# A change to a kernel

A Trainium2 kernel in raw Bass. Each change is traced through the code before it is run; then its result is given, and at the end why.

## The inputs

From the reference program:

~~~python
D_MODEL = 2048
BATCH = 1
SEQ = 256
DEPTH = 2
N_MIXERS = 4
WIDTH = D_MODEL
EPS = 1e-6
CONV_WIDTH = 31
HG_HEAD_DIM = 128
HG_HEADS = WIDTH // HG_HEAD_DIM
HG_CHUNK = 64
DA_HEAD_DIM = 128
DA_HEADS = WIDTH // (2 * DA_HEAD_DIM)
DA_V_DIM = 2 * DA_HEAD_DIM
ROPE_THETA = 500000.0
ROPE_DIM = DA_HEAD_DIM // 4
Q_BLOCK = 128
FN_GROUPS = 8
FN_GROUP_DIM = WIDTH // FN_GROUPS
N_CONV = len(range(0, DEPTH, N_MIXERS))
N_HGRN = len(range(1, DEPTH, N_MIXERS))
N_DIFF = len(range(2, DEPTH, N_MIXERS))
N_FNET = len(range(3, DEPTH, N_MIXERS))
DEPTH_2 = 1
NUM_MIXERS = 2
ATT_HEAD_DIM = 64
ATT_Q_HEADS = D_MODEL // ATT_HEAD_DIM
ATT_KV_HEADS = ATT_Q_HEADS // 8
ATT_GROUP = ATT_Q_HEADS // ATT_KV_HEADS
WINDOW = 128
ATT_BLOCK = WINDOW
ROPE_THETA_2 = 10000.0
QKV_WIDTH = (ATT_Q_HEADS + 2 * ATT_KV_HEADS) * ATT_HEAD_DIM
SSM_D_INNER = 2 * D_MODEL
SSM_HEAD_DIM = 64
SSM_HEADS = SSM_D_INNER // SSM_HEAD_DIM
SSM_GROUPS = 8
SSM_HEADS_PER_GROUP = SSM_HEADS // SSM_GROUPS
def setup_inputs(seed=0):
    out = dict(first_inputs(seed))
    for name, value in second_inputs(seed + 1).items():
        if name != "x":
            out[name + "_2"] = value
    return out
def setup_inputs(seed=0):
    import zlib
    import numpy as np
    out = dict(_drawn_inputs(seed))
    spreads = {}
    factors = {'conv_norm': 3.629,
     'conv_dw_b': 2.884,
     'conv_ln_g': 4.503,
     'conv_ln_b': 5.29,
     'hgrn_o_norm': 5.939,
     'mixer_norm_2': 8.0,
     'ffn_norm_2': 6.002,
     'attn_q_norm_2': 8.0,
     'attn_k_norm_2': 8.0,
     'attn_sinks_2': 41.104}
    for name, (base, spread) in spreads.items():
        noise = np.random.default_rng([zlib.crc32(name.encode()), seed]).standard_normal(out[name].shape)
        drawn = base * np.exp(spread * noise) if base else spread * noise
        out[name] = jnp.asarray(drawn.astype(out[name].dtype))
    for name, factor in factors.items():
        out[name] = (out[name] * factor).astype(out[name].dtype)
    return out
~~~

## The kernel

This version passes the check below. Parts that the changes do not touch are left out, as marked.

~~~python
from contextlib import ExitStack
import numpy as np
import concourse.bass as bass
from concourse import mybir
F32 = mybir.dt.float32
F32R = mybir.dt.float32r
I32 = mybir.dt.int32
ACT = mybir.ActivationFunctionType
ALU = mybir.AluOpType
AX = mybir.AxisListType
P = 128
D = 2048
S = 256
TB = S // P
# ... lines 15 to 19 left out
EPS = 1e-6
# ... lines 21 to 26 left out
HD = 64
QH = D // HD
KVH = QH // 8
# ... lines 30 to 43 left out
def low_by_pool(ph, n):
    i = n - ph["kv_q"].chunk0 if isinstance(n, int) else -1
    return 24 <= i < 50 and i % 8 < 2
class Phase:
    def __init__(self, iters, per_iter, chunk0, pair0, uses0, chunks=CPG, lead=0):
        self.chunk0, self.pair0, self.uses0 = chunk0, pair0, uses0
# ... lines 50 to 56 left out
        self.chunk1 = chunk0 + iters * len(self.seq)
# ... lines 58 to 60 left out
    def base(self, j):
        return self.chunk0 + j * len(self.seq)
# ... lines 63 to 68 left out
def phases():
    out, chunk, pair, uses = {}, 0, 0, [0, 0]
    for name, iters, per, more in (
            ("conv_ab", 4, 2, {}), ("conv_z", 1, 4, {}), ("conv_out", 1, 4, {}), ("hgrn", 4, 4, {}),
            ("hgrn_z", 1, 4, {}), ("hgrn_out", 1, 4, {}), ("kv_q", 1, 5, {}), ("att_out", 1, 4, {"lead": 2}),
# ... lines 74 to 83 left out
    def put(self, tick, step):
        self.setdefault(tick, []).append(step)
        return self
# ... lines 87 to 92 left out
def build(nc, t, out):
    ph = phases()
    ctx = ExitStack()
    with ctx:
        def sb(stack, name, shape, dt=F32):
            return stack.enter_context(nc.sbuf_tensor(name, shape, dt))
        def sem(name):
            return ctx.enter_context(nc.semaphore(name))
# ... lines 101 to 103 left out
        x = sb(ctx, "x", [P, TB, D])
        h_hi = sb(ctx, "h_hi", [P, KT, S], F32R)
        h_lo = sb(ctx, "h_lo", [P, KT, S], F32R)
        fg = sb(ctx, "fg", [P, TB, GC])
        ident = sb(ctx, "ident", [P, P])
        feat = sb(ctx, "feat", [P, KT, ROWS])
        eps = sb(ctx, "eps", [P, 2])
        ssq = sb(ctx, "ssq", [P, TB, 4])
        rms = sb(ctx, "rms", [P, 2, TB])
        rs = sb(ctx, "rs", [P, 4, TB])
# ... lines 114 to 121 left out
        inv_freq = sb(mix, "inv_freq", [P, HD // 2])
        onorm = sb(mix, "onorm", [P, P])
        qkn = sb(mix, "qkn", [P, 2, HD])
        sinks = sb(mix, "sinks", [P, QH])
        posi = sb(mix, "posi", [P, TB], I32)
        lbt = sb(mix, "lbt", [P, 2, 2, KT])
        lbj = sb(mix, "lbj", [P, 2, 2, HPG])
        cs = sb(mix, "cs", [P, 2, TB, HD // 2])
        sb(mix, "align_low", [P, 40])
        conv_s = ExitStack()
        y_lo = sb(conv_s, "y_lo", [P, KT, S], F32R)
        vpad = sb(conv_s, "vpad", [P, KT, VP])
        cy = sb(conv_s, "cy", [P, KT, S])
        szt = sb(conv_s, "szt", [P, KT, S])
        atok = sb(conv_s, "atok", [P, TB, GC])
        sg = sb(conv_s, "sg", [P, TB, GC])
        xT = szt
        sq = sb(conv_s, "sq", [P, TB, GC])
        ln_std = sb(conv_s, "ln_std", [P, S])
        ln_rstd = sb(conv_s, "ln_rstd", [P, S])
        conv_s.close()
        hs = ExitStack()
        o_all = sb(hs, "o_all", [P, 4, TB, GC])
        qtok = sb(hs, "qtok", [P, TB, GC])
        aftok = sb(hs, "aftok", [P, TB, GC])
        abtok = sb(hs, "abtok", [P, TB, GC])
        vtok = sb(hs, "vtok", [P, TB, GC])
        sz = sb(hs, "sz", [P, TB, GC])
        qT = sb(hs, "qT", [P, HPG, S])
        kf = sb(hs, "kf", [P, HPG, S])
        kb = sb(hs, "kb", [P, HPG, S])
        Bc = sb(hs, "Bc", [P, HPG, S])
        Xc = sb(hs, "Xc", [P, HPG, S])
        E = sb(hs, "E", [P, 2, 2, HPG, S])
        ST = sb(hs, "ST", [P, 2, HPG, 2, P])
        SB = sb(hs, "SB", [P, HPG, 2, P // 2])
        back = sb(hs, "back", [P, 2, HPG])
        ssh = sb(hs, "ssh", [P, 3, 2 * HPG])
        powers = sb(hs, "powers", [P, 2 * HPG])
        gate_rows = (qtok, aftok, abtok, sz)
        hs.close()
        yl2 = ExitStack()
        hy_lo = sb(yl2, "hy_lo", [P, KT, S], F32R)
        apad = sb(yl2, "apad", [P, 5, TB, GC])
        kvtok = sb(yl2, "kvtok", [P, TB, GC])
        aq = sb(yl2, "aq", [P, TB, GC])
        asq = apad[:, 0, :, :]
        ar = apad[:, 1, :, :]
        kdup = apad[:, 3, :, :].rearrange("p a (b c d) -> p a b c d", b=KVH, c=2)
        kT = sb(yl2, "kT", [P, KVH, S])
        aqT = sb(yl2, "aqT", [P, 4, S])
        sm = sb(yl2, "sm", [P, 9, 4 * P])
        PT = sb(yl2, "PT", [P, 4, 3 * P])
        rot = sb(yl2, "rot", [P, 2, 4, TB, HD // 2])
# ... lines 176 to 181 stand in the diff
        f_lo = sb(ctx, "f_lo", [P, FKT, S], F32R)
        acc = ctx.enter_context(nc.psum_tensor("acc", [P, 2, TB, GC], F32))
        T = ctx.enter_context(nc.psum_tensor("T", [P, 4, 512], F32))
        T01 = T[:, 0:2, :]
        T23 = T[:, 2:4, :]
        def gate_banks(k):
            return T01 if k % 2 else T23
        raw_in = [sem(f"raw_in{s}") for s in range(SLOTS)]
        hi_ready, split_ready, chunk_used = sem("hi_ready"), sem("split_ready"), sem("chunk_used")
        pair_free = [sem("pair_free0"), sem("pair_free1")]
        small_in, table_in, x_in = sem("small_in"), sem("table_in"), [sem(f"x_in{k}") for k in range(4)]
        const_ready, feat_in, xT_in = sem("const_ready"), sem("feat_in"), [sem(f"xT_in{k}") for k in range(4)]
        norm0_in = sem("norm0_in")
        powers_in = sem("powers_in")
        lb_diff, lb_ready = sem("lb_diff"), sem("lb_ready")
        x_done = sem("x_done")
        n_sq, n_ms, n_std, n_rstd, n_T, n_hi, n_lo = (sem(f"norm_{s}") for s in ("sq", "ms", "std", "rstd", "T", "hi", "lo"))
        c_a, c_sg, c_v, c_T, c_pad, c_tap = (sem(f"conv_{s}") for s in ("a", "sg", "v", "T", "pad", "tap"))
        c_msum, c_mcopy, c_vcopy, c_vfold = (sem(f"ln_{s}") for s in ("msum", "mcopy", "vcopy", "vfold"))
        c_z, c_zT, c_zc, c_mean, c_d, c_sq, c_var, c_std, c_n, c_act, c_g, c_hi, c_lo = (
            sem(f"ln_{s}") for s in ("z", "zT", "zc", "mean", "d", "sq", "var", "std", "n", "act", "g", "hi", "lo"))
        g_raw, g_T, g_act, g_lb, g_D, g_E, g_G, g_mm, g_S = (
            sem(f"hgrn_{s}") for s in ("raw", "T", "act", "lb", "D", "E", "G", "mm", "S"))
        g_sb = sem("hgrn_blocks")
        g_av, g_o, g_ss, g_std, g_on, g_zr, g_z, g_y, g_yT, g_hi, g_lo = (
            sem(f"hgrn_{s}") for s in ("av", "o", "ss", "std", "on", "zr", "z", "y", "yT", "yhi", "ylo"))
        a_cs, a_ang, a_ev, a_sq, a_ss, a_std, a_rp, a_T, a_cp = (
            sem(f"att_{s}") for s in ("cs", "ang", "ev", "sq", "ss", "std", "rope", "T", "cp"))
        a_s, a_sm, a_m, a_p, a_inv, a_n, a_pt, a_ptc, a_o, a_hi, a_lo = (
            sem(f"att_{s}") for s in ("s", "sm", "m", "p", "inv", "n", "pt", "ptc", "o", "yhi", "ylo"))
        def probabilities(h):
            return sm[:, h, P:2 * P], sm[:, h, 2 * P:4 * P]
        def with_sink(h):
            s = sm[:, :, :].rearrange("p a b -> p (a b)")
            return s[:, 4 * P * h + P - 1:4 * P * h + 2 * P], s[:, 4 * P * h + 2 * P:4 * P * h + 4 * P + 1]
        f_g, f_y, f_T, f_h, f_l = (sem(f"ffn_{s}") for s in ("g", "y", "T", "hi", "lo"))
        out_ready, out_done, half_done = sem("out_ready"), sem("out_done"), sem("half_done")
        def rounded(ap):
            return ap.bitcast(F32)
        def flat(ap):
            return ap.rearrange("p a b -> p (a b)")
        def norm_of(s, kt):
            return feat[:, kt, R_NORM0 + s:R_NORM0 + s + 1] if s else norm0[:, kt:kt + 1]
        def group_columns(k):
            return slice(k * GC, (k + 1) * GC)
        def slots(base, i):
            return base + i, i % SLOTS, base * (16 // SLOTS) + 16 * (i // SLOTS + 1)
        block = ctx.enter_context(nc.Block())
        @block.sync
        def _(sp):
# ... lines 232 to 240 left out
            def stream(name, j, source, hooks=None):
                base = ph[name].base(j)
                for i, (k, c) in enumerate(ph[name].seq):
# ... lines 244 to 253 left out
                at = Hooks()
                if is_first(j):
                    for k in range(4):
                        at.put(k, lambda k=k: turned_in(k)).put(4 + k, lambda k=k: x_rows_in(k))
                    at.put(8, features_in).put(9, identity_in)
                stream("conv_ab", j, lambda k: (W, k * D + j * GC), at)
            ab(0)
            with sp.Fori(1, 4) as j:
                ab(j)
            stream("conv_z", 0, lambda k: (W, 2 * D + k * GC))
            stream("conv_out", 0, lambda k: (t["conv_w_out"][0], k * GC))
            with sp.Fori(0, 4) as j:
                stream("hgrn", j, lambda k: (t["hgrn_w_in"][0], k * D + j * GC))
            stream("hgrn_z", 0, lambda k: (t["hgrn_w_in"][0], 4 * D + k * GC))
            stream("hgrn_out", 0, lambda k: (t["hgrn_w_out"][0], k * GC))
            stream("kv_q", 0, lambda k: (t["attn_w_qkv_2"][0], (k - 1) * GC if k else D))
            stream("att_out", 0, lambda k: (t["attn_w_o_2"][0], k * GC))
            with sp.Fori(0, FJ) as j:
                stream("gate_up", j, lambda k: (t[("ffn_w_gate_2", "ffn_w_up_2")[k]][0], j * GC))
            stream("down", 0, lambda k: (t["ffn_w_down_2"][0], k * GC))
            rows = out.rearrange("a (b p) d -> p (a b) d", p=P)
            for k in range(3):
                sp.wait_ge(out_ready, k + 1)
                sp.dma_start(rows[:, :, group_columns(k)], x[:, :, group_columns(k)]).then_inc(out_done, 16)
            for tb in range(TB):
                sp.wait_ge(out_ready, 4 + tb)
                sp.dma_start(rows[:, tb, group_columns(3)], x[:, tb, group_columns(3)]).then_inc(out_done, 16)
            sp.wait_ge(out_done, 80)
        @block.gpsimd
        def _(pool):
            nc.gpsimd.memset(eps[:, 0:1], EPS).then_inc(const_ready, 1)
            nc.gpsimd.memset(eps[:, 1:2], LN_MIN).then_inc(const_ready, 1)
            nc.gpsimd.memset(ones[:, :], (QUARTER * D) ** -0.5).then_inc(const_ready, 1)
            nc.gpsimd.memset(vpad[:, :, :], 0.0).then_inc(const_ready, 1)
            def v_out(j):
                pool.wait_ge(c_a, j + 1)
                pool.wait_ge(c_sg, j + 1)
                nc.gpsimd.tensor_tensor(atok[:, :, :], atok[:, :, :], sg[:, :, :], ALU.mult).then_inc(c_v, 1)
            pool.wait_ge(split_ready, FIRST_LOWS)
            for n in range(FIRST_LOWS, ph["conv_out"].chunk0):
                pool.wait_ge(hi_ready, n + 1)
                slot = n % SLOTS
                nc.gpsimd.tensor_tensor(w_lo[:, slot, :, :], raw[:, slot, :, :], rounded(w_hi[:, slot, :, :]),
                                        ALU.subtract).then_inc(split_ready, 1)
                if n >= 32 and n % 16 == 2 and n < 80:
                    v_out(n // 16 - 1)
            nc.gpsimd.memset(powers[:, :], -0.5).then_inc(powers_in, 1)
            pool.wait_ge(powers_in, 1)
# ... lines 302 to 308 stand in the diff
                    nc.gpsimd.tensor_tensor(w_lo[:, n % SLOTS, :, :], raw[:, n % SLOTS, :, :], rounded(w_hi[:, n % SLOTS, :, :]),
                                            ALU.subtract).then_inc(split_ready, 1)
        @block.tensor
        def _(pe):
            def transposes(dst, src, done):
                for q in range(4):
                    for tb in range(TB):
                        at = (q % 2) * S + tb * P
                        last = nc.tensor.transpose(dst[:, q // 2, at:at + P], src[:, tb, q * P:(q + 1) * P], ident[:, :])
                last.then_inc(done, 1)
            def stream(name, j, hi, lo, hooks=None, need=None):
                p = ph[name]
                base = p.base(j)
                for i, (k, c) in enumerate(p.seq):
                    n, slot, _ = slots(base, i)
                    if need is not None and k == 0:
                        need(c)
                    if c == 0 and not (isinstance(p.use(j, k), int) and p.use(j, k) == 0):
                        pe.wait_ge(pair_free[p.pair(k)], 2 * p.use(j, k))
                    pe.wait_ge(split_ready, n + 1)
                    ends = name == "down" and i == len(p.seq) - 1
                    for kk, tb in ((0, 0), (1, 0), (0, 1), (1, 1)) if ends else ((0, 0), (0, 1), (1, 0), (1, 1)):
                        kt = c * CK + kk
                        o, a = acc[:, p.pair(k), tb, :], slice(tb * P, (tb + 1) * P)
                        nc.tensor.matmul(o, hi[:, kt, a], w_hi[:, slot, kk, :], start=kt == 0, stop=False)
                        nc.tensor.matmul(o, hi[:, kt, a], w_lo[:, slot, kk, :], start=False, stop=False)
                        last = nc.tensor.matmul(o, lo[:, kt, a], w_hi[:, slot, kk, :], start=False,
                                                stop=kt == p.chunks * CK - 1)
                        if ends and (kk, tb) == (1, 0):
                            last.then_inc(half_done, 1)
                        if (kk, tb) == (0, 1):
                            for f in (hooks or {}).get(i - 0.5, ()):
                                f()
                    last.then_inc(chunk_used, 1)
                    for f in (hooks or {}).get(i, ()):
                        f()
            def x_turn(s, k, free=None):
                pe.wait_ge(x_done, 4 * (s - 1) + k + 1)
                if k:
                    pe.wait_ge(n_lo, 4 * s + k)
                if free is not None:
                    pe.wait_ge(*free)
                transposes(T01, x[:, :, group_columns(k)], n_T)
            def x_turns(name, s, free):
                at = Hooks()
                for k in range(4):
                    at.put(ph[name].end(k) + 2 + 2 * late(name, k) // 3,
# ... lines 356 to 438 left out
            def av(j):
                pe.wait_ge(g_sb, j + 1)
                for h in range(HPG):
                    v = lambda s: vtok[:, s, h * P:(h + 1) * P]
                    for tb in range(TB):
# ... lines 444 to 475 left out
            def k_turn():
                pe.wait_ge(a_rp, 1)
                for h in range(KVH):
                    for tb in range(TB):
# ... lines 480 to 488 left out
            def scores(g, half):
# ... lines 490 to 494 left out
                for h in range(4 * half, 4 * half + 4, 2):
                    heads = [(a, slice(HD * (a % 2), HD * (a % 2) + HD)) for a in (h, h + 1)]
# ... lines 497 to 511 left out
            def mix_v(g, i):
                pe.wait_ge(a_ptc, 8 * g + 2 * i + 2)
                v = lambda tb: kvtok[:, tb, S + g * HD:S + (g + 1) * HD]
                for tb in range(TB):
                    for h in (2 * i, 2 * i + 1):
                        o = T[HD * (h % 2):HD * (h % 2) + HD, 2 + i // 2, (i % 2) * S + tb * P:(i % 2) * S + S]
# ... lines 518 to 528 left out
            stream("kv_q", 0, h_hi, h_lo, x_turns("hgrn_out", 2, None).later(32).with_(at), normed(2))
# ... lines 530 to 548 left out
        def _(act):
# ... lines 550 to 560 left out
            def stream(name, j, hooks=None):
                base = ph[name].base(j)
                for i in range(len(ph[name].seq)):
# ... lines 564 to 567 left out
                    A(w_hi[:, slot, :, :], raw[:, slot, :, :], ACT.Copy).then_inc(hi_ready, 1)
                    for f in (hooks or {}).get(i, ()):
                        f()
            def evacuate(name, j, k, norm, dst, func=ACT.Copy, done=None):
                act.wait_ge(n_rstd, norm + 1)
                act.wait_ge(chunk_used, ph[name].done(j, k))
                for tb in range(TB):
                    A(dst[:, tb, :], acc[:, ph[name].pair(k), tb, :], func, scale=rs[:, norm, tb:tb + 1]).then_inc(pair_free[ph[name].pair(k)], 1)
                nc.scalar.drain().then_inc(done, 1)
            def x_hi(s, k):
# ... lines 578 to 581 left out
                for q in range(4):
                    kt = 4 * k + q
                    src = xT[:, kt, :] if s == 0 else T[:, q // 2, (q % 2) * S:(q % 2 + 1) * S]
                    last = A(h_hi[:, kt, :], src, ACT.Copy, scale=norm_of(s, kt))
                last.then_inc(n_hi, 1)
            def x_squares(s, k):
# ... lines 588 to 592 left out
                for tb in range(TB):
                    last = A(fg[:, tb, :], x[:, tb, group_columns(k)], ACT.Square, accum_out=ssq[:, tb, k:k + 1])
                last.then_inc(n_sq, 1)
            def x_std(s):
                act.wait_ge(n_ms, s + 1)
                A(rms[:, 1, :], rms[:, 0, :], ACT.Sqrt, scale=1.0 / D, bias=eps[:, 0:1]).then_inc(n_std, 1)
            def x_norm(name, s):
                at = Hooks()
                for k in range(4):
                    e = ph[name].end(k)
                    at.put(e + 3, lambda k=k: x_squares(s, k)).put(e + 4 + late(name, k), lambda k=k: x_hi(s, k))
                return at.put(ph[name].end(3) + 5, lambda: x_std(s))
            act.wait_ge(const_ready, 2)
            A(rms[:, 1, 0:1], eps[:, 0:1], ACT.Sqrt)
            act.wait_ge(norm0_in, 16)
            def bounds_out():
                act.wait_ge(feat_in, 16)
                act.wait_ge(lb_diff, 2)
                for d in range(2):
                    A(lbt[:, d, 1, :], lbt[:, d, 0, :], ACT.Sigmoid, scale=-1.0)
# ... lines 613 to 652 left out
            def ln_square(q):
# ... lines 654 to 657 left out
                if q == 3:
                    A(ln_std[:, 0:1], eps[:, 0:1], ACT.Sqrt)
# ... lines 660 to 665 left out
            def ln_root():
                act.wait_ge(c_vfold, 1)
                A(ln_std[:, :], T[:, 2, 0:S], ACT.Sqrt, bias=eps[:, 0:1]).then_inc(c_std, 1)
            def ln_act(u):
                act.wait_ge(c_n, u + 1)
                for kt in (2 * u, 2 * u + 1):
                    last = A(cy[:, kt, :], cy[:, kt, :], ACT.Silu, scale=feat[:, kt, R_LNG:R_LNG + 1], bias=feat[:, kt, R_LNB:R_LNB + 1])
# ... lines 673 to 703 left out
            def gates(j, d):
# ... lines 705 to 710 left out
                A(flat((kf, kb)[d][:, :, :]), flat(a), ACT.Sigmoid, scale=-1.0).then_inc(g_act, 1)
            def ln_f(j, d):
# ... lines 713 to 715 left out
                for h in range(HPG):
                    last = A(s[:, h, :], s[:, h, :], ACT.Ln, scale=lbj[:, d, 1, h:h + 1], bias=lbj[:, d, 0, h:h + 1])
                last.then_inc(g_act, 1)
            def ln_k(j, d):
                act.wait_ge(g_G, 9 * j + 1)
                k = (kf, kb)[d]
                for h in range(HPG):
                    last = A(k[:, h, :], k[:, h, :], ACT.Ln, scale=lbj[:, d, 1, h:h + 1], bias=eps[:, 1:2])
                last.then_inc(g_act, 1)
            def cross_keys(j):
                act.wait_ge(g_D, 8 * j + 1)
                for h in range(HPG):
                    A(E[:, 0, 0, h, 0:P], kf[:, h, 0:P], ACT.Exp, bias=Bc[:, h, P - 1:P])
                    A(E[:, 0, 0, h, P:S], kb[:, h, P:S], ACT.Exp, bias=back[:, 1, h:h + 1])
            def cross_queries(j):
                for h in range(HPG):
                    A(E[:, 0, 1, h, 0:P], Xc[:, h, 0:P], ACT.Exp, scale=-1.0, bias=Xc[:, h, P:P + 1])
                    last = A(E[:, 0, 1, h, P:S], Bc[:, h, P:S], ACT.Exp, bias=back[:, 0, h:h + 1])
                last.then_inc(g_E, 1)
            def exp(j, s):
                act.wait_ge(g_D, 8 * j + s)
                e = E[:, (s + 1) % 2, :, :, :].rearrange("p a b c -> p (a b c)")
                A(e, e, ACT.Exp).then_inc(g_E, 1)
# ... lines 739 to 769 left out
            def process(j):
                at = Hooks().put(3, lambda: q_copy(j)).put(4, lambda: gates(j, 0)).put(5, lambda: gates(j, 1))
                for d in range(2):
                    at.put(6 + d, lambda d=d: ln_f(j, d)).put(8 + d, lambda d=d: ln_k(j, d))
                at.put(10, lambda: take(j, 0)).put(12, lambda: cross_keys(j)).put(13, lambda: cross_queries(j))
                for s in range(1, 9):
                    if s > 1:
                        at.put(14 if s == 2 else 11 + 2 * s, lambda s=s: exp(j, s))
                    if s < ACT_TAKES:
                        at.put(13 + 2 * s, lambda s=s: take(j, s))
                return at.put(29, lambda: blocks(j)).put(31, lambda: o_out(j))
            def rest(j):
                return Hooks() if isinstance(j, int) and j < 0 else process(j).later(32)
            def qaai(j):
                at = x_norm("conv_out", 1).later(32) if is_first(j) else Hooks().put(0, lambda: raw_out(j - 1, 3, vtok)).with_(process(j - 1)).with_(rest(j - 2))
                for k, dst in enumerate((qtok, aftok, abtok)):
                    at.put(8 * k + 10, lambda k=k, dst=dst: raw_out(j, k, dst))
                stream("hgrn", j, at)
            qaai(0)
            qaai(1)
            with act.Fori(2, 4) as j:
                qaai(j)
            def hz_out(k):
                act.wait_ge(g_T, 12)
                evacuate("hgrn_z", 0, k, 1, gate_rows[k], ACT.Silu if k == 3 else ACT.Copy, g_zr)
            def hz_silu(k):
                A(flat(gate_rows[k][:, :, :]), flat(gate_rows[k][:, :, :]), ACT.Silu).then_inc(g_z, 1)
            def hz_hi(k):
                act.wait_ge(g_yT, k + 1)
                for b in range(2):
                    A(flat(y_hi[:, 4 * k + 2 * b:4 * k + 2 * b + 2, :]), gate_banks(k)[:, b, :], ACT.Copy).then_inc(g_hi, 1)
            at = Hooks().put(0, lambda: raw_out(3, 3, vtok)).with_(process(3)).with_(rest(2))
            for k in range(4):
                at.put(8 * k + 10, lambda k=k: hz_out(k)).put(GATE_AT[k] + 3, lambda k=k: hz_hi(k))
                if k < 3:
                    at.put(28 + k, lambda k=k: hz_silu(k))
            stream("hgrn_z", 0, at)
            def sines():
                act.wait_ge(a_ang, 1)
                A(cs[:, 0, :, :].rearrange("p a b -> p (a b)"), ang[:, 0, :, :].rearrange("p a b -> p (a b)"), ACT.Sin)
                A(cs[:, 1, :, :].rearrange("p a b -> p (a b)"), ang[:, 1, :, :].rearrange("p a b -> p (a b)"), ACT.Sin).then_inc(a_cs, 1)
            stream("hgrn_out", 0, at.later(32).with_(x_norm("hgrn_out", 2)).put(16, sines))
            def q_out(g):
                if g >= 0:
                    act.wait_ge(a_rp, g + 1)
                src = kvtok if g < 0 else aq
                evacuate("kv_q", 0, g + 1, 2, src, ACT.Copy, a_ev)
                if g >= 0:
# ... lines 818 to 828 stand in the diff
                for b in range(2):
                    A(flat(dst[:, 2 * b:2 * b + 2, :]), T[:, b, :], ACT.Copy).then_inc(a_cp, 1)
            def exps(g, i):
                act.wait_ge(a_m, 2 * g + i // 2 + 1)
                for h in (2 * i, 2 * i + 1):
                    for tb, s in enumerate(with_sink(h)):
                        k = 8 * tb + h
                        A(s, s, ACT.Exp, bias=ast[:, 2, k:k + 1], accum_out=ast[:, 4, k:k + 1])
                nc.scalar.drain().then_inc(a_p, 1)
            def p_copy(g, i):
                for h in (2 * i, 2 * i + 1):
                    act.wait_ge(a_pt, 8 * g + h + 1)
                    if 4 * g + i >= 2:
                        act.wait_ge(a_o, 4 * g + i - 1)
                    A(PT[:, h % 4, :], T[:, h % 2, 0:3 * P], ACT.Copy).then_inc(a_ptc, 1)
            def y_out_hi(g, b):
                act.wait_ge(a_o, 4 * g + 2 * b + 2)
                A(flat(y_hi[:, 4 * g + 2 * b:4 * g + 2 * b + 2, :]), T[:, 2 + b, :], ACT.Copy).then_inc(a_hi, 1)
# ... lines 847 to 853 stand in the diff
                        at.put(e + 9 + i, lambda g=g, i=i: exps(g, i))
                    for i in range(4):
                        at.put(e + 11 + i, lambda g=g, i=i: p_copy(g, i))
                    for b in range(2):
                        at.put(e + 13 + 2 * b, lambda g=g, b=b: y_out_hi(g, b))
            stream("kv_q", 0, x_norm("hgrn_out", 2).later(32).with_(at))
            stream("att_out", 0, at.later(40).with_(x_norm("att_out", 3)))
            def g_out(j):
                if not is_first(j):
                    act.wait_ge(f_T, j)
                evacuate("gate_up", j, 0, 3, fg, ACT.Silu, f_g)
            def f_hi_out(j):
                act.wait_ge(f_T, j + 1)
                for b in range(2):
                    A(f_hi[:, bass.ds(4 * j + 2 * b, 2), :], T[:, b, :].rearrange("p (a b) -> p a b", a=2),
                      ACT.Copy).then_inc(f_h, 1)
            def gu(j):
                at = x_norm("att_out", 3).later(32) if is_first(j) else Hooks().put(5, lambda: f_hi_out(j - 1))
                stream("gate_up", j, at.put(10, lambda: g_out(j)))
            gu(0)
            gu(1)
            with act.Fori(2, FJ) as j:
                gu(j)
            stream("down", 0, Hooks().put(5, lambda: f_hi_out(FJ - 1)))
        @block.vector
        def _(dve):
            V = nc.vector
            TT = nc.vector.tensor_tensor
            STT = nc.vector.scalar_tensor_tensor
            def settle():
                return nc.vector.drain()
            def stream(name, j, hooks=None):
                base = ph[name].base(j)
                for i in range(len(ph[name].seq)):
                    n, slot, _ = slots(base, i)
                    if low_by_pool(ph, n):
                        for f in (hooks or {}).get(i, ()):
                            f()
                        continue
                    if isinstance(n, int) and low_by_pool(ph, n - 1):
                        dve.wait_ge(split_ready, n)
                    dve.wait_ge(hi_ready, n + 1)
                    TT(w_lo[:, slot, :, :], raw[:, slot, :, :], rounded(w_hi[:, slot, :, :]), ALU.subtract).then_inc(split_ready, 1)
                    for f in (hooks or {}).get(i, ()):
                        f()
            def low(dst, src, hi, done):
                TT(dst, src, rounded(hi), ALU.subtract).then_inc(done, 1)
            def x_lo(s, k):
                dve.wait_ge(n_hi, 4 * s + k + 1)
                for q in range(4):
                    kt = 4 * k + q
                    src = xT[:, kt, :] if s == 0 else T[:, q // 2, (q % 2) * S:(q % 2 + 1) * S]
                    last = STT(out=h_lo[:, kt, :], in0=src,
                               scalar=norm_of(s, kt), in1=rounded(h_hi[:, kt, :]),
                               op0=ALU.mult, op1=ALU.subtract)
                last.then_inc(n_lo, 1)
            def residual(name, k):
# ... lines 911 to 913 left out
                else:
                    dve.wait_ge(chunk_used, ph[name].done(0, k))
                for tb in range(TB):
                    if ends and tb:
                        settle().then_inc(out_ready, 1)
                        dve.wait_ge(chunk_used, ph[name].done(0, k))
                    TT(x[:, tb, group_columns(k)], acc[:, ph[name].pair(k), tb, :], x[:, tb, group_columns(k)],
                       ALU.add).then_inc(pair_free[ph[name].pair(k)], 1)
                settle().then_inc(out_ready if name == "down" else x_done, 1)
            def x_sums(s):
                dve.wait_ge(n_sq, 4 * (s + 1))
                V.tensor_reduce(rms[:, 0, :], ssq[:, :, :], AX.X, ALU.add).then_inc(n_ms, 1)
            def x_rstd(s):
                dve.wait_ge(n_std, s + 1)
                V.reciprocal(rs[:, s, :], rms[:, 1, :]).then_inc(n_rstd, 1)
            def x_norm(name, s):
                at = Hooks()
                for k in range(4):
                    e = ph[name].end(k)
                    at.put(e + 2, lambda k=k: residual(name, k)).put(e + 5 + late(name, k), lambda k=k: x_lo(s, k))
                return at.put(ph[name].end(3) + 4, lambda: x_sums(s)).put(ph[name].end(3) + 6, lambda: x_rstd(s))
            def taps(j):
                for i in range(GROUP_TAPS):
# ... lines 937 to 944 left out
                    if tap == 0:
                        V.tensor_scalar(y, v, w, feat[:, kt, R_DWB:R_DWB + 1], ALU.mult, ALU.add).then_inc(c_tap, 1)
                    else:
                        STT(out=cy[:, kt, :] if tap == TAPS - 1 else y, in0=v, scalar=w, in1=y, op0=ALU.mult,
                            op1=ALU.add).then_inc(c_tap, 1)
# ... lines 950 to 960 left out
            def v_out(j):
                dve.wait_ge(c_a, j + 1)
                dve.wait_ge(c_sg, j + 1)
                TT(atok[:, :, :], atok[:, :, :], sg[:, :, :], ALU.mult).then_inc(c_v, 1)
# ... lines 965 to 969 left out
            def centre():
                settle()
# ... lines 972 to 975 left out
            def ln_scale(u):
                TT(unit(u), unit(u), ln_rstd[:, :].unsqueeze(1).to_broadcast([P, 2, S]), ALU.mult).then_inc(c_n, 1)
            def ln_gate(u):
                dve.wait_ge(c_zc, u + 1)
                dve.wait_ge(c_act, u + 1)
                TT(unit(u), unit(u), szt[:, 2 * u:2 * u + 2, :], ALU.mult).then_inc(c_g, 1)
# ... lines 982 to 984 left out
            def ln_rate():
                dve.wait_ge(c_std, 1)
                V.reciprocal(ln_rstd[:, :], ln_std[:, :])
                settle()
# ... lines 989 to 998 left out
            dve.wait_ge(split_ready, ph["conv_out"].chunk0)
            stream("conv_out", 0, at.with_(x_norm("conv_out", 1)))
            dve.wait_ge(lb_ready, 2)
            V.tensor_scalar(lbt[:, :, 0, :], lbt[:, :, 0, :], LN_MIN, None, ALU.max)
            settle()
            dve.wait_ge(table_in, 16 * 8)
            def bounds_of(j):
                if not is_first(j):
                    dve.wait_ge(g_act, 7 * j)
                V.tensor_copy(lbj[:, :, :, :], lbt[:, :, :, bass.ds(4 * j, 4)]).then_inc(g_lb, 1)
            def diagonal(j):
                dve.wait_ge(g_lb, j + 1)
                dve.wait_ge(g_act, 7 * j + 3)
                for h in range(HPG):
                    V.tensor_scalar(E[:, 1, 1, h, :], kf[:, h, :], lbj[:, 0, 1, h:h + 1], None, ALU.mult)
                settle()
                for h in range(HPG):
                    last = STT(out=E[:, 1, 1, h, :], in0=kb[:, h, :], scalar=lbj[:, 1, 1, h:h + 1],
                               in1=E[:, 1, 1, h, :], op0=ALU.mult, op1=ALU.add)
                last.then_inc(g_G, 1)
            def scan_f(j):
                dve.wait_ge(g_act, 7 * j + 4)
                for h in range(HPG):
                    V.tensor_tensor_scan(Bc[:, h, :], Bc[:, h, :], Bc[:, h, :], 0.0, ALU.add, ALU.bypass)
            def scan_b(j):
                dve.wait_ge(g_act, 7 * j + 5)
                lf = E[:, 1, 0, :, :]
                for h in range(HPG):
                    V.tensor_tensor_scan(Xc[:, h, 1:S], lf[:, h, 0:S - 1], lf[:, h, 0:S - 1], 0.0, ALU.add, ALU.bypass)
                V.memset(Xc[:, :, 0:1], 0.0)
                settle()
            def keys(j, d):
# ... lines 1031 to 1033 left out
                else:
                    TT(kb[:, :, :], kb[:, :, :], Xc[:, :, :], ALU.add)
                    V.tensor_scalar(back[:, 0, :], Bc[:, :, P - 1], -1.0, None, ALU.mult)
                    V.tensor_scalar(back[:, 1, :], Xc[:, :, P], -1.0, None, ALU.mult)
                    settle().then_inc(g_D, 1)
# ... lines 1039 to 1048 left out
            def diffs(j, s):
# ... lines 1050 to 1057 left out
                TT(gl, rf, kl, ALU.add)
# ... lines 1059 to 1061 left out
            def weigh(j, s):
                e = E[:, (s + 1) % 2, :, :, :]
                dve.wait_ge(g_E, 8 * j + s)
                TT(e[:, 1, :, :], e[:, 1, :, :], qT[:, :, :], ALU.mult).then_inc(g_G, 1)
            def take(j, s):
                settle()
# ... lines 1068 to 1070 left out
                V.memset(none[:, :], 0.0)
                V.copy_predicated(SB[:, :, :, :].rearrange("p a b c -> p (a b) c"),
                                  lmask[:, s - ACT_TAKES, :].unsqueeze(1).to_broadcast([P, 8, HB]),
                                  T[:, 2 + s % 2, :].rearrange("p (a c) -> p a c", c=HB)).then_inc(g_S, 1)
            def o_norm(j):
                dve.wait_ge(g_o, 2 * (j + 1))
                V.tensor_reduce(ssh[:, 0, :], E[:, 1, 1, :, :].rearrange("p a (b c) -> p (a b) c", c=P), AX.X, ALU.add)
                settle()
                V.tensor_scalar(ssh[:, 1, :], ssh[:, 0, :], 1.0 / P, EPS, ALU.mult, ALU.add).then_inc(g_ss, 1)
            def o_scale(j):
                dve.wait_ge(g_std, j + 1)
                e = E[:, 1, 0, :, :].rearrange("p a (b c) -> p (a b) c", c=P)
                TT(e, e, ssh[:, 2, :].unsqueeze(2).to_broadcast([P, 8, P]), ALU.mult)
                settle()
                TT(o_all[:, bass.ds(j, 1), :, :].rearrange("p z a (b c) -> p (z a b) c", c=P), e,
                   onorm[:, :].unsqueeze(1).to_broadcast([P, 8, P]), ALU.mult).then_inc(g_on, 1)
# ... lines 1087 to 1105 left out
            def gate(k):
                dve.wait_ge(g_on, k + 1)
                dve.wait_ge(*((g_zr, 4) if k == 3 else (g_z, k + 1)))
                TT(gate_rows[k][:, :, :], gate_rows[k][:, :, :], o_all[:, k, :, :], ALU.mult).then_inc(g_y, 1)
            def z_lo(k):
                for b in range(2):
                    dve.wait_ge(g_hi, 2 * k + b + 1)
                    kk = slice(4 * k + 2 * b, 4 * k + 2 * b + 2)
                    low(flat(hy_lo[:, kk, :]), gate_banks(k)[:, b, :], flat(y_hi[:, kk, :]), g_lo)
            at = process(3).with_(rest(2))
            for k in range(4):
                at.put((29, 30, 31, 35)[k], lambda k=k: gate(k)).put(GATE_AT[k] + 4, lambda k=k: z_lo(k))
            stream("hgrn_z", 0, at)
            def angles():
                V.tensor_copy(posf[:, :], posi[:, :])
                settle()
                for tb in range(TB):
                    V.tensor_scalar(ang[:, 2, tb, :], inv_freq[:, :], posf[:, tb:tb + 1], None, ALU.mult)
                settle()
                a2 = ang[:, 2, :, :].rearrange("p a b -> p (a b)")
                c1 = 6.28125
                c2 = float(np.float32(TWO_PI - c1).view(np.uint32).__and__(np.uint32(0xFFFFF000)).view(np.float32))
                c3 = TWO_PI - c1 - c2
                magic = 1.5 * 2.0 ** 23
                for i, shift in enumerate((np.pi / 2, 0.0)):
                    a = ang[:, i, :, :].rearrange("p a b -> p (a b)")
                    turns = cs[:, i, :, :].rearrange("p a b -> p (a b)")
                    V.tensor_scalar(turns, a2, 1 / TWO_PI, shift / TWO_PI, ALU.mult, ALU.add)
                    settle()
                    V.tensor_scalar(turns, turns, magic, None, ALU.add)
                    settle()
                    V.tensor_scalar(turns, turns, magic, None, ALU.subtract)
                    settle()
                    STT(out=a, in0=turns, scalar=-c1, in1=a2, op0=ALU.mult, op1=ALU.add)
                    settle()
                    STT(out=a, in0=turns, scalar=-c2, in1=a, op0=ALU.mult, op1=ALU.add)
                    settle()
                    STT(out=a, in0=turns, scalar=-c3, in1=a, op0=ALU.mult, op1=ALU.add)
                    settle()
                    V.tensor_scalar(a, a, shift, None, ALU.add)
                    settle()
                    V.tensor_scalar(a, a, 3.1415925, -3.1415925, ALU.min, ALU.max)
                settle().then_inc(a_ang, 1)
            def rotations():
                dve.wait_ge(a_cs, 1)
                H2 = HD // 2
                for w in range(2):
                    for i, (f, half) in enumerate(((0, 0), (0, 1), (1, 1), (1, 0))):
                        STT(out=rot[:, w, i, :, :], in0=cs[:, f, :, :], scalar=1.0 if w else HD ** -0.5,
                            in1=qkn[:, w, half * H2:(half + 1) * H2].unsqueeze(1).to_broadcast([P, TB, H2]), op0=ALU.mult, op1=ALU.mult)
                settle()
            stream("hgrn_out", 0, at.later(32).with_(x_norm("hgrn_out", 2)).put(15, angles).put(18, rotations))
            def sums(g):
# ... lines 1159 to 1173 stand in the diff
                    dve.wait_ge(a_ev, g + 2)
                if g > 0:
                    dve.wait_ge(a_T, g + 1)
                r = [rot[:, 1 if g < 0 else 0, i, :, :].unsqueeze(2).to_broadcast([P, TB, nh, H2]) for i in range(4)]
                dst = kdup[:, :, :, 0, :] if g < 0 else ar[:, :, :].rearrange("p a (b c) -> p a b c", c=HD)
                tmp = apad[:, 2, :, 0:nh * HD].rearrange("p a (b c) -> p a b c", c=HD)
                d1, d2, t1, t2 = dst[:, :, :, 0:H2], dst[:, :, :, H2:HD], tmp[:, :, :, 0:H2], tmp[:, :, :, H2:HD]
                x1, x2 = src[:, :, :, 0:H2], src[:, :, :, H2:HD]
                TT(d1, x1, r[0], ALU.mult)
                TT(d2, x2, r[1], ALU.mult)
                TT(t1, x2, r[2], ALU.mult)
                TT(t2, x1, r[3], ALU.mult)
                settle()
                TT(d1, d1, t1, ALU.subtract)
                TT(d2, d2, t2, ALU.add)
                if g < 0:
                    settle()
                    for tb in range(TB):
                        V.tensor_copy(kdup[:, tb, :, 1, :], kdup[:, tb, :, 0, :])
                settle().then_inc(a_rp, 1)
            def masked(g, half):
                if half == 0:
# ... lines 1196 to 1202 stand in the diff
                for h in range(4 * half, 4 * half + 4):
                    dve.wait_ge(a_s, 8 * g + h + 1)
                    for tb, s in enumerate(probabilities(h)):
                        keys = slice(0, P) if tb == 0 else slice(P, 3 * P)
                        last = STT(out=s, in0=T[:, h % 4, keys], scalar=ast[:, 8, 8 * tb + h:8 * tb + h + 1], in1=wmask[:, keys],
                                   op0=ALU.mult, op1=ALU.add)
                    last.then_inc(a_sm, 1)
            def maxima(g, half):
                settle()
                h = slice(4 * half, 4 * half + 4)
                m = ast[:, 2, :].rearrange("p (a b) -> p a b", a=2)[:, :, h]
                s = sm[:, :, :].rearrange("p a b -> p (a b)")
                first, second = (s[:, a + 4 * P * 4 * half:a + 4 * P * (4 * half + 4)].rearrange("p (a b) -> p a b", a=4)
                                 for a in (P - 1, 2 * P))
                V.tensor_reduce(m[:, 0, :], first[:, :, 0:P + 1], AX.X, ALU.max)
                V.tensor_reduce(m[:, 1, :], second[:, :, 0:2 * P + 1], AX.X, ALU.max)
                settle()
                V.tensor_scalar(m, m, -1.0, None, ALU.mult)
                settle().then_inc(a_m, 1)
            def scale_p(g, i):
                dve.wait_ge(a_p, 4 * g + i + 1)
                l, inv = (ast[:, r, :].rearrange("p (a b) -> p a b", a=2)[:, :, 2 * i:2 * i + 2] for r in (4, 6))
                V.reciprocal(inv, l)
                settle()
                for h in (2 * i, 2 * i + 1):
                    for tb, s in enumerate(probabilities(h)):
                        last = V.tensor_scalar(s, s, ast[:, 6, 8 * tb + h:8 * tb + h + 1], None, ALU.mult)
                last.then_inc(a_n, 1)
            def y_low(g, b):
                dve.wait_ge(a_hi, 2 * g + b + 1)
                kk = slice(4 * g + 2 * b, 4 * g + 2 * b + 2)
                low(flat(hy_lo[:, kk, :]), T[:, 2 + b, :], flat(y_hi[:, kk, :]), a_lo)
            at = Hooks()
            for g in range(-1, 4):
                e = 16 + 8 * g
                at.put(e + 2 if g < 0 else e + 5, lambda g=g: sums(g)).put(e + 5, lambda g=g: rope(g))
                if g >= 0:
                    at.put(e + 7, lambda g=g: masked(g, 0)).put(e + 7, lambda g=g: maxima(g, 0))
                    at.put(e + 8, lambda g=g: masked(g, 1)).put(e + 8, lambda g=g: scale_p(g, 0)).put(e + 8, lambda g=g: maxima(g, 1))
                    for i in range(1, 4):
                        at.put(e + 9 + i, lambda g=g, i=i: scale_p(g, i))
                    for b in range(2):
                        at.put(e + 14 + b, lambda g=g, b=b: y_low(g, b))
            stream("kv_q", 0, x_norm("hgrn_out", 2).later(32).with_(at))
            stream("att_out", 0, at.later(40).with_(x_norm("att_out", 3)))
            def u_out(j):
                dve.wait_ge(f_g, j + 1)
                dve.wait_ge(chunk_used, ph["gate_up"].done(j, 1))
                for tb in range(TB):
                    STT(out=fg[:, tb, :], in0=acc[:, ph["gate_up"].pair(1), tb, :], scalar=rs[:, 3, tb:tb + 1], in1=fg[:, tb, :],
                        op0=ALU.mult, op1=ALU.mult).then_inc(pair_free[ph["gate_up"].pair(1)], 1)
                settle().then_inc(f_y, 1)
# ... lines 1255 to 1267 left out
            for k in range(3):
                at.put(ph["down"].end(k) + 2, lambda k=k: residual("down", k))
            stream("down", 0, at)
            residual("down", 3)
def constants():
# ... lines 1273 to 1278 left out
    inv = (np.float32(10000.0) ** (-np.arange(0, HD, 2, dtype=np.float32) / np.float32(HD))).astype(np.float32)
# ... lines 1280 to 1304 left out
~~~

## The check

Each version is built for the chip and then run in the instruction-level simulator with its race detector on. The run must end, and the outputs must be finite and agree with the reference within bounds. A version can fail by a data race, a semaphore race, a deadlock, NaN or inf, wrong values, a read of memory that it has not written, or a refusal by the build. The simulator fills memory that was never written with NaN and refuses most reads of bytes that still belong to an earlier tile.

## Change 1, to the kernel above

~~~diff
--- before.py
+++ after.py
@@ -176,6 +176,7 @@
         ang = sb(yl2, "ang", [P, 3, TB, HD // 2])
         posf = sb(yl2, "posf", [P, TB])
         ast = sb(yl2, "ast", [P, 9, 16])
+        half_powers = sb(yl2, "half_powers", [P, 16])
         yl2.close()
         mix.close()
         f_hi = sb(ctx, "f_hi", [P, FKT, S], F32R)
@@ -302,7 +303,18 @@
             for j in range(4):
                 pool.wait_ge(g_ss, j + 1)
                 nc.gpsimd.tensor_tensor(ssh[:, 2, :], ssh[:, 1, :], powers[:, :], ALU.pow).then_inc(g_std, 1)
+            def q_root(g):
+                w = 2 * KVH if g < 0 else 16
+                pool.wait_ge(a_ss, g + 2)
+                nc.gpsimd.tensor_tensor(ast[:, 8, 0:w], ast[:, 1, 0:w], half_powers[:, 0:w], ALU.pow).then_inc(a_std, 1)
+            pool.wait_ge(hi_ready, ph["kv_q"].chunk0 + 1)
+            nc.gpsimd.memset(half_powers[:, :], -0.5).then_inc(powers_in, 1)
+            pool.wait_ge(powers_in, 2)
+            q_root(-1)
             for n in range(ph["kv_q"].chunk0, ph["att_out"].chunk1):
+                i = n - ph["kv_q"].chunk0
+                if 16 <= i <= 40 and i % 8 == 6:
+                    q_root(i // 8 - 2)
                 if low_by_pool(ph, n):
                     pool.wait_ge(split_ready, n)
                     pool.wait_ge(hi_ready, n + 1)
@@ -818,11 +830,6 @@
                     act.wait_ge(a_ss, g + 1)
                 w = KVH * HD if g < 0 else GC
                 A(asq[:, :, 0:w], src[:, :, 0:w], ACT.Square).then_inc(a_sq, 1)
-            def q_std(g):
-                act.wait_ge(a_ss, g + 2)
-                w = 2 * KVH if g < 0 else 16
-                A(ast[:, 1, 0:w], ast[:, 0, 0:w], ACT.Sqrt, scale=1.0 / HD, bias=eps[:, 0:1]).then_inc(a_std, 1)
-                A(ast[:, 5, 0:1], eps[:, 0:1], ACT.Exp)
             def qk_copy(g):
                 act.wait_ge(a_T, g + 2)
                 dst = kT if g < 0 else aqT
@@ -847,7 +854,7 @@
             at = Hooks()
             for g in range(-1, 4):
                 e = 16 + 8 * g
-                at.put(e + 2 if g < 0 else e + 4, lambda g=g: q_out(g)).put(e + 3 if g < 0 else e + 6, lambda g=g: q_std(g))
+                at.put(e + 2 if g < 0 else e + 4, lambda g=g: q_out(g))
                 at.put(e + 9 if g < 0 else e + 7, lambda g=g: qk_copy(g))
                 if g >= 0:
                     for i in range(4):
@@ -1159,15 +1166,15 @@
                 dve.wait_ge(a_sq, g + 2)
                 nh = KVH if g < 0 else 8
                 V.tensor_reduce(ast[:, 0, 0:TB * nh].rearrange("p (a b) -> p a b", a=TB),
-                                asq[:, :, 0:nh * HD].rearrange("p a (b c) -> p a b c", c=HD), AX.X, ALU.add).then_inc(a_ss, 1)
+                                asq[:, :, 0:nh * HD].rearrange("p a (b c) -> p a b c", c=HD), AX.X, ALU.add)
+                settle()
+                V.tensor_scalar(ast[:, 1, 0:TB * nh], ast[:, 0, 0:TB * nh], 1.0 / HD, EPS, ALU.mult, ALU.add).then_inc(a_ss, 1)
             def rope(g):
                 nh = KVH if g < 0 else 8
                 H2 = HD // 2
                 src = (kvtok if g < 0 else aq)[:, :, 0:nh * HD].rearrange("p a (b c) -> p a b c", c=HD)
                 if g < 0:
                     dve.wait_ge(a_std, 1)
-                    V.reciprocal(ast[:, 8, 0:TB * nh], ast[:, 1, 0:TB * nh])
-                    settle()
                     TT(src, src, ast[:, 8, 0:TB * nh].rearrange("p (a b) -> p a b", a=TB).unsqueeze(3).to_broadcast([P, TB, nh, HD]), ALU.mult)
                     settle()
                 else:
@@ -1196,7 +1203,6 @@
                     if g:
                         dve.wait_ge(a_pt, 8 * g)
                     dve.wait_ge(a_std, g + 2)
-                    V.reciprocal(ast[:, 8, :], ast[:, 1, :])
                     V.tensor_copy(sm[:, 0:8, P - 1], sinks[:, 8 * g:8 * g + 8])
                     V.tensor_copy(sm[:, 1:9, 0], sinks[:, 8 * g:8 * g + 8])
                     settle()
~~~

### Trace

1. The diff, in order.
 - New SBUF tensor `half_powers` [P,16] F32, last in stack `yl2`.
 - Pool: new `q_root(g)` waits `a_ss`, reads `ast` row 1 and `half_powers`, writes `ast` row 8 and increments `a_std`. A memset of `half_powers` raises `powers_in`. `q_root(-1)` precedes the loop, with further calls inside it at `16 <= i <= 40 and i % 8 == 6`.
 - ACT: `q_std` is removed (wait on `a_ss`, Sqrt into row 1, `a_std`, a one-element Exp into row 5), along with its hook.
 - DVE `sums`: a drain, then a `tensor_scalar` into row 1 that carries `a_ss`.
 - DVE `rope(-1)` and `masked(g, 0)`: the reciprocals into row 8 are removed, with one `settle()` in rope.

2. Space and placement. In `yl2`: `hy_lo` 16384, `apad` 20480, `kvtok`, `aq`, `kT`, `aqT` 4 x 4096, `sm` 18432, `PT` 6144, `rot` 2048, `ang` 768, `posf` 8, `ast` 576, giving about 81224 bytes. The new tensor adds 64. Stack `hs` starts at the same base: 16384 + 5 x 4096 + 5 x 4096 + 16384 + 8192 + 2048 and small ones, above 83968. The peak does not move.

3. Who else owns the bytes of `half_powers`? Offset about 81230 lies inside `ST` of `hs` (73728 to 81920). The memset follows `pool.wait_ge(hi_ready, ph["kv_q"].chunk0 + 1)`. ACT gives that increment only after its whole `hgrn_z` and `hgrn_out` streams, which contain `o_out(3)`. The `o_out` body and the PE reads of `ST` are in omitted lines, so the exact wait is not visible. Nothing printed shows an access left open at that point. Later, `f_hi` does not reach these bytes, and it is written only from `gate_up` on, after the attention chain.

4. `powers_in`: the first memset raises it to 1, waited at 1. The second raises it to 2, waited at 2. Both are on Pool and strictly in sequence. The wait also orders the memset before the pow read. `ALU.pow` on Pool with SBUF operands has the form already used on `ssh`. Row 1 holds mean square plus EPS, so the power -0.5 gives the value that Sqrt and reciprocal gave. For g = -1 the width is 2 * KVH = 8, matching TB * nh = 8; otherwise 16.

5. DVE `sums(g)`: reduce into row 0, `settle()`, then `tensor_scalar` row 0 to row 1 with `a_ss`. Could `a_ss` now fire before `asq` is fully read? The drain precedes the second instruction, so the reduce has finished. The count stays one per g: 1 after g = -1, then 2 to 5. ACT's `act.wait_ge(a_ss, g + 1)` before Square still means that sums(g-1) is complete.

6. Row 1 overwrite. sums(0) at tick 21 writes row 1, and Pool read it in q_root(-1). DVE has by then passed `dve.wait_ge(a_std, 1)` in rope(-1) at tick 13. sums(1) at tick 29 follows masked(0,0) at 23, which waits `a_std` 2. That closes for the middle trips.

7. Row 8 overwrite by another engine. q_root(1) writes row 8 while masked(0, half) reads it as scalar. q_root(1) waits `a_ss` >= 3, given by sums(1) at DVE tick 29, after masked(0,1) at tick 24 and behind a drain. The reads are finished. q_root(0) against rope(-1)'s read at tick 13: sums(0) at tick 21 orders it in the same way.

8. Removed ACT block. What relied on its wait for `a_ss`? The next `q_out` has its own `a_rp` and `a_ss` waits, and `exps` waits `a_m`. Row 5 has no printed reader. The removed DVE reciprocal needed a drain before its readers; now the `a_std` wait orders Pool's write before DVE's reads, since the increment sits on the pow instruction.

9. Does Pool block while DVE waits for it? Pool's chunks in kv_q and att_out are i = 24, 25, 32, 33, 40, 41, 48, 49. q_root(0) at i = 22 needs sums(0) at DVE tick 21, before any Pool chunk. q_root(1) at i = 30 needs sums(1) at tick 29; DVE crosses tick 26 once chunks 24 and 25 are split, which Pool did before 30. q_root(2) at i = 38 needs tick 37, with 32 and 33 already done. No cycle there.

10. How many `a_std` increments are produced? Pool's test `16 <= i <= 40 and i % 8 == 6` over i from 0 upward: 22 qualifies with 22 // 8 - 2 = 0; 30 qualifies with 3 - 2 = 1; 38 qualifies with 4 - 2 = 2. The next residue-6 value is 46, which exceeds 40. With `q_root(-1)` the calls are g = -1, 0, 1, 2. `a_std` ends at 4.

11. How many are needed? DVE hooks use `for g in range(-1, 4)`, so g = 3 exists, with e = 40 and `masked(3, 0)` at tick 47. It waits `dve.wait_ge(a_std, g + 2)`, that is 5. kv_q has 5 x 8 = 40 chunks, so the hook runs in att_out through `at.later(40)` at tick 7. Could another instruction supply the fifth increment? The former supplier was `q_std(3)` on ACT at tick 46, now deleted. The Pool block is printed to its end, with only the low-half subtract after the test. No other printed line increments `a_std`.

12. Following the stall. DVE completes the split of chunk i = 47, then waits in its hook forever. Pool can still split 48 and 49 and then ends. Chunk 50 falls outside `i < 50` and belongs to DVE, so `split_ready` never reaches it and PE stops in att_out. ACT's `exps(3, 0)` waits `a_m` >= 7, which maxima(3, 0) never gives. SP waits for `out_ready`, which also never comes.

13. Weighing. The row 1 and row 8 handoffs close by `a_ss`, `a_std` and the drains, and the placement of `half_powers` shows no visible fault. The missing q_root(3) is independent of schedule: demand is 5, supply 4. The forecast is a hang in att_out, at masked(3, 0).

Verdict before the run: it deadlocks (chance of passing: 2 in 100).

### Result

The version deadlocked.

~~~text
DeadlockException: Deadlock detected!
simulate(): machine quiescent with 50 timeline(s) still parked — deadlock:
  core 0 I-11252: parked on SemWait { wait: SyncWait { sync_type: semaphore, id: 188, ant_name: Some("att_m"), wait_mode: sem_ge_imm, wait_value: Some(7), wait_reg: None }, receive_overhead_ns: 8 }
  core 0 I-14425: parked on SemWait { wait: SyncWait { sync_type: semaphore, id: 182, ant_name: Some("att_std"), wait_mode: sem_ge_imm, wait_value: Some(5), wait_reg: None }, receive_overhead_ns: 7 }
  core 0 I-14985: parked on SemWait { wait: SyncWait { sync_type: semaphore, id: 96, ant_name: Some("barrier_Pool_Activation_PE_DVE_SP_gather"), wait_mode: sem_ge_imm, wait_value: Some(4), wait_reg: None }, receive_overhead_ns: 8 }
  core 0 I-6921: parked on SemWait { wait: SyncWait { sync_type: semaphore, id: 187, ant_name: Some("att_sm"), wait_mode: sem_ge_imm, wait_value: Some(28), wait_reg: None }, receive_overhead_ns: 29 }
[cut]
~~~

## Trying a fix

Steps 10 and 11 already found this fault: `att_std` is `a_std`, parked at 5 in `masked(3, 0)` after only four increments, because the bound 40 excludes i = 46. The `att_m` wait for 7 is `exps(3, 0)`, as step 12 foresaw. The message is cut after four timelines.

~~~diff
--- before.py
+++ after.py
@@ -314,5 +314,5 @@
             for n in range(ph["kv_q"].chunk0, ph["att_out"].chunk1):
                 i = n - ph["kv_q"].chunk0
-                if 16 <= i <= 40 and i % 8 == 6:
+                if 16 <= i <= 46 and i % 8 == 6:
                     q_root(i // 8 - 2)
                 if low_by_pool(ph, n):
~~~

At i = 46 the call is `q_root(3)`, the fifth increment. It waits for `a_ss` 5 from `sums(3)` at DVE tick 45, which needs Pool chunks 40 and 41, already split, and not 48 or 49. Index 54 exceeds the bound, so the count stays five. Row 8 is safe behind the drain in `sums(3)`, and no space changes. What remains is a fault in att_out or later that the stall hid; it looks unlikely. Chance of passing: 93 in 100.

The patched version passed the check.

The run confirms that the patch cures the fault: `q_root(3)` at i = 46 gives `masked(3, 0)` its fifth `a_std` increment, and no later fault appears in the simulator; the patched version was not run on a chip. It adds no wait that the other groups lack and gives up no part of the change. The hunks of the change were tested only together.

## Why change 1 failed

The deciding rule is arithmetic from the code: a wait for at least a count is never met when all the increments that the program gives the semaphore add up to less than that count. Here each gives one, so four instructions reach only 4. Before the change, ACT's `q_std` hooks and DVE's waits were both laid out by `for g in range(-1, 4)`, so supply and demand agreed group by group.

A chip would hang too, since the Trainium skill's page "Debugging Trainium Hangs" names unsatisfiable semaphore waits as a cause. That is not run.

The trace in hindsight. The forecast was right. Steps 10 and 11 decided it.

Step 12 likely names the wrong wait for PE: "`split_ready` never reaches it and PE stops in att_out". The message shows a wait on `att_sm` for 28, which is 24 from three groups plus the four increments of `masked(3, 0)`. It is likely PE's, and PE likely stops on it. Step 12 is also likely wrong on SP, "SP waits for `out_ready`": before that wait SP must stream all of `att_out`, `gate_up` and `down` through a few reused slots, so it likely stops earlier on a slot that is never freed, in lines left out. What step 12 says of DVE and of `exps(3, 0)` fits the message.

Step 3 rested on the omitted `o_out` and PE lines. The patched version keeps the placement of `half_powers`, the row 1 and row 8 handoffs and the removed ACT block, so the check settles the doubts of steps 3 to 9 for the simulator.

To carry over. When a producer moves from hooks run per group to an index test in another engine's loop, list every index the test admits, map each to its group, and compare the total of increments with the largest value waited for, including groups whose hooks spill into the next stream.
